# A change to a kernel

A Trainium2 kernel in Tile. Each change is traced through the code before it is run; then its result is given, and at the end why.

## The inputs

From the reference program:

~~~python
D_MODEL = 1024
BATCH = 1
SEQ = 256
DEPTH = 2
HEAD_DIM = 64
N_HEADS = D_MODEL // HEAD_DIM
N_HEADS_A = N_HEADS // 2
N_HEADS_B = N_HEADS - N_HEADS_A
WIDTH_A = N_HEADS_A * HEAD_DIM
WIDTH_B = N_HEADS_B * HEAD_DIM
CHUNK = 128
Q_BLOCK = 128
CONV_WIDTH = 3
CONV_DIM = D_MODEL
D_FF = ((8 * D_MODEL // 3 + 127) // 128) * 128
MACARON_WEIGHT = 0.5
N_SUB = 3
N_EVEN = (DEPTH + 1) // 2
N_ODD = DEPTH // 2
EPS = 1e-6
kernel_name = "hybrid_gmlp_stickbreak_shortconv_macaron_adaln"
_drawn_inputs = setup_inputs
def setup_inputs(seed: int = 0) -> dict:
    key = jax.random.key(seed)
    ks = jax.random.split(key, 18)
    f32 = jnp.float32
    D = D_MODEL
    def nrm(k, shape, fan_in):
        return jax.random.normal(k, shape, f32) * (fan_in ** -0.5)
    return {
        "x": jax.random.normal(ks[0], (BATCH, SEQ, D), f32),
        "c": jax.random.normal(ks[1], (BATCH, D), f32),
        "mod_w": nrm(ks[2], (DEPTH, D, 3 * N_SUB * D), D) * 0.5,
        "mod_b": 0.02 * jax.random.normal(ks[3], (DEPTH, 3 * N_SUB * D), f32),
        "norm_g": 1.0 + 0.02 * jax.random.normal(ks[4], (DEPTH, N_SUB, D), f32),
        "ffn_w_gate": nrm(ks[5], (DEPTH, 2, D, D_FF), D),
        "ffn_w_up": nrm(ks[6], (DEPTH, 2, D, D_FF), D),
        "ffn_w_down": nrm(ks[7], (DEPTH, 2, D_FF, D), D_FF),
        "hy_w_in": nrm(ks[8], (N_EVEN, D, 2 * WIDTH_A + 3 * WIDTH_B), D),
        "hy_w_out": nrm(ks[9], (N_EVEN, WIDTH_A + WIDTH_B, D), WIDTH_A + WIDTH_B),
        "gm_vnorm_g": 1.0 + 0.02 * jax.random.normal(ks[10], (N_EVEN, WIDTH_A), f32),
        "gm_w_s": nrm(ks[11], (N_EVEN, N_HEADS_A, CHUNK, CHUNK), CHUNK),
        "gm_b_s": 1.0 + 0.02 * jax.random.normal(ks[12], (N_EVEN, N_HEADS_A, CHUNK), f32),
        "sc_w_in": nrm(ks[13], (N_ODD, D, 3 * CONV_DIM), D),
        "sc_conv_w": nrm(ks[14], (N_ODD, CONV_WIDTH, CONV_DIM), CONV_WIDTH),
        "sc_w_out": nrm(ks[15], (N_ODD, CONV_DIM, D), CONV_DIM),
        "final_norm_g": 1.0 + 0.02 * jax.random.normal(ks[16], (D,), f32),
    }
def setup_inputs(seed=0):
    import zlib
    import numpy as np
    out = dict(_drawn_inputs(seed))
    spreads = {}
    factors = {'norm_g': 3.909, 'gm_vnorm_g': 8.0, 'gm_b_s': 8.0, 'final_norm_g': 2.86}
    for name, (base, spread) in spreads.items():
        noise = np.random.default_rng([zlib.crc32(name.encode()), seed]).standard_normal(out[name].shape)
        drawn = base * np.exp(spread * noise) if base else spread * noise
        out[name] = __import__('jax').numpy.asarray(drawn.astype(out[name].dtype))
    for name, factor in factors.items():
        out[name] = (out[name] * factor).astype(out[name].dtype)
    return out
~~~

## The kernel

This version passes the check below. Parts that the changes do not touch are left out, as marked.

~~~python
from contextlib import ExitStack
import concourse.bass as bass
import concourse.tile as tile
from concourse import mybir
from concourse._compat import with_exitstack
from concourse.masks import make_identity
F32 = mybir.dt.float32
F32R = mybir.dt.float32r
AF = mybir.ActivationFunctionType
ALU = mybir.AluOpType
AX = mybir.AxisListType
P = 128
D = 1024
S = 256
NC = D // P
D_FF = 2816
NFP = D_FF // 256
HD = 64
EPS = 1e-6
NS = 3
XC = S + 2
RAW = 4
HALF = 8
MRAW = 2
LEAD = 5
WARM = (6, 14, 24)
RK = 4
LOW = 3
SLACK = 200.0
AHEAD = 4
class Pace:
    HOP = 120.0
    def __init__(self):
        self.pe = self.dve = self.act = self.pool = self.dma = 0.0
        self.seen = {}
        self.rings = {}
    @staticmethod
    def span(ap):
        pitch = ap.ap[0][0]
        lo = ap.offset % pitch if pitch else ap.offset
        return ap.tensor.name, lo, lo + 1 + sum(abs(st) * (n - 1) for st, n in ap.ap[1:])
    def after(self, engine, ins, outs):
        t = 0.0
        for aps, reads in ((ins, False), (outs, True)):
            for ap in aps:
                name, lo, hi = self.span(ap)
                for (a, b, write, who), when in self.seen.get(name, {}).items():
                    if (write or reads) and a < hi and lo < b:
                        t = max(t, when if who == engine else when + self.HOP)
        return t
    def op(self, engine, cost, ins, outs):
        end = max(getattr(self, engine), self.after(engine, ins, outs)) + cost
        setattr(self, engine, end)
        for aps, write in ((ins, False), (outs, True)):
            for ap in aps:
                name, lo, hi = self.span(ap)
                self.seen.setdefault(name, {})[(lo, hi, write, engine)] = end
        return end
    def put(self, ap, when):
        name, lo, hi = self.span(ap)
        self.seen.setdefault(name, {})[(lo, hi, True, "")] = when
    def last(self, ap):
        return max(self.seen.get(ap.tensor.name, {"": 0.0}).values())
    def ring(self, key, bufs, ap):
        r = self.rings.setdefault(key, [])
        if len(r) >= bufs:
            self.put(ap, self.last(r[-bufs]))
        r.append(ap)
@with_exitstack
def trunk(ctx: ExitStack, tc: tile.TileContext, x, c, mod_w, cols,
# ... lines 71 to 73 left out
    const = ctx.enter_context(tc.tile_pool(name="const", bufs=1))
    rawp = ctx.enter_context(tc.tile_pool(name="raw", bufs=RAW))
    mrawp = ctx.enter_context(tc.tile_pool(name="mraw", bufs=MRAW))
    hip = ctx.enter_context(tc.tile_pool(name="hi", bufs=HALF))
    lop = ctx.enter_context(tc.tile_pool(name="lo", bufs=HALF))
    work = ctx.enter_context(tc.tile_pool(name="work", bufs=2))
    mix = ctx.enter_context(tc.tile_pool(name="mix", bufs=1))
    psg = ctx.enter_context(tc.tile_pool(name="psg", bufs=4, space=bass.MemoryType.PSUM))
    psd = ctx.enter_context(tc.tile_pool(name="psd", bufs=4, space=bass.MemoryType.PSUM))
    ctx.enter_context(tc.manual_schedule())
    clk = Pace()
    def free(ap):
        n = 1
        for d in ap.shape[1:]:
            n *= d
        return n
    def new(pool, tag, name, bufs, shape=(P, S), dtype=F32):
        t = pool.tile(list(shape), dtype, tag=tag, name=name, bufs=bufs)
        clk.ring((id(pool), tag), bufs, t)
        return t
    def gbank(name):
        return new(psg, "g", name, 4, (P, 512))
    def dbank(name):
        return new(psd, "d", name, 4, (P, 512))
    def mm(out_, lhsT, rhs, start, stop):
        n = free(rhs)
        clk.op("pe", max(109.0, n / 2.4 + 2.4) if rhs.dtype == F32R else max(215.0, n / 0.6), [lhsT, rhs], [out_])
        return nc.tensor.matmul(out=out_, lhsT=lhsT, rhs=rhs, start=start, stop=stop, skip_group_check=True)
    def tp(out_, in_, idn):
        clk.op("pe", 110.0, [in_, idn], [out_])
        nc.tensor.transpose(out=out_, in_=in_, identity=idn)
    state = {"on": False, "filling": False}
    def fill_dve(ins, outs):
        if not state["on"] or state["filling"]:
# ... lines 108 to 110 left out
        while True:
# ... lines 112 to 115 left out
            else:
                break
        state["filling"] = False
    def fill_act(ins, outs):
        if not state["on"] or state["filling"]:
            return
        state["filling"] = True
        t = clk.after("act", ins, outs) + 100
        while can_h() and hi_start() + 950 <= t:
            split_hi()
        state["filling"] = False
    def aps(*xs):
        return [x for x in xs if hasattr(x, "tensor")]
    def tt(out_, a, b, op):
        fill_dve([a, b], [out_])
        nc.vector.tensor_tensor(out=out_, in0=a, in1=b, op=op)
        return clk.op("dve", free(out_) / 0.96 + 70, [a, b], [out_])
    def ts(out_, a, s1, s2, op0, op1=None):
        kw = dict(op1=op1) if op1 is not None else {}
        fill_dve(aps(a, s1, s2), [out_])
        nc.vector.tensor_scalar(out=out_, in0=a, scalar1=s1, scalar2=s2, op0=op0, **kw)
        return clk.op("dve", free(out_) / 1.92 + 75, aps(a, s1, s2), [out_])
    def stt(out_, a, s, b, op0, op1):
        fill_dve(aps(a, s, b), [out_])
        nc.vector.scalar_tensor_tensor(out=out_, in0=a, scalar=s, in1=b, op0=op0, op1=op1)
        return clk.op("dve", free(out_) / 0.96 + 130, aps(a, s, b), [out_])
    def copy_v(out_, in_):
        fill_dve([in_], [out_])
        nc.vector.tensor_copy(out=out_, in_=in_)
        return clk.op("dve", free(out_) / 0.96 + 70, [in_], [out_])
    def dot_v(src, dst, scale, init):
        ins = [src, cond] + aps(scale, init)
        fill_dve(ins, [dst, src])
        nc.vector.tensor_tensor_reduce(out=src, in0=src, in1=cond, scale=scale, scalar=init, op0=ALU.mult,
                                       op1=ALU.add, accum_out=dst)
        return clk.op("dve", free(src) / 0.96 + 130, ins, [dst, src])
    def sum_v(out_, in_):
        fill_dve([in_], [out_])
        nc.vector.tensor_reduce(out=out_, in_=in_, axis=AX.X, op=ALU.add)
        return clk.op("dve", free(in_) / 0.96 + 70, [in_], [out_])
    def act(out_, in_, func, **kw):
        extra = aps(kw.get("bias"), kw.get("scale"), kw.get("accum_out"))
        fill_act([in_] + extra, [out_])
        nc.scalar.activation(out=out_, in_=in_, func=func, **kw)
        return clk.op("act", free(out_) * 0.833 + 92 * (1 + len(extra)), [in_] + extra, [out_])
    def cp(out_, in_):
        fill_act([in_], [out_])
        nc.scalar.copy(out=out_, in_=in_)
        return clk.op("act", free(out_) * 0.833 + 92, [in_], [out_])
    def mul(out_, in_, m):
        fill_act([in_] + aps(m), [out_])
        nc.scalar.mul(out=out_, in_=in_, mul=m)
        return clk.op("act", free(out_) * 0.833 + 185, [in_] + aps(m), [out_])
    def table(name):
        clk.act += 1285.0
        nc.scalar.preload_act_table_set(name)
    def mul_p(out_, a, b):
        nc.gpsimd.tensor_tensor(out=out_, in0=a, in1=b, op=ALU.mult)
        return clk.op("pool", free(out_) * 2.0 + 100, [a, b], [out_])
    def keep_if(t, pattern, cmp, mult=-1):
        nc.gpsimd.affine_select(out=t, in_=t, pattern=pattern, base=0, channel_multiplier=mult, compare_op=cmp,
                                fill=0.0)
        return clk.op("pool", free(t) * 1.0 + 110, [t], [t])
    rows_c = const.tile([8, P], F32, name="rows_c")
    nc.sync.dma_start(out=rows_c, in_=c.rearrange("b (r p) -> (b r) p", p=P))
    xT = const.tile([P, NC, S], F32, name="xT")
    for i in range(2):
        nc.sync.dma_start(out=xT[:, 4 * i:4 * i + 4, :], in_=x[:, 4 * i:4 * i + 4, :])
        clk.put(xT[:, 4 * i:4 * i + 4, :], 3600.0 + 1300 * i)
    G0, FG, CW, VG, MB = 0, 48, 56, 80, 84
    cols_sb = const.tile([P, 228], F32, name="cols_sb")
    nc.sync.dma_start(out=cols_sb, in_=cols)
    clk.put(cols_sb, 5500.0)
    cols_a = cols_sb[:, 0:MB]
    cols_b = cols_sb[:, MB:MB + 144].rearrange("p (l r) -> p l r", l=2)
    clk.put(rows_c, 2300.0)
    clk.dma = 5500.0
    ident = const.tile([P, P], F32, name="ident")
    make_identity(nc, ident)
    ones = const.tile([P, 1], F32, name="ones")
    nc.vector.memset(ones, 1.0)
    eps_t = const.tile([P, 1], F32, name="eps_t")
    nc.vector.memset(eps_t, EPS)
    mean_w = const.tile([P, P], F32, name="mean_w")
    nc.gpsimd.memset(mean_w, 1.0 / D)
    neg1 = const.tile([P, P], F32, name="neg1")
    nc.gpsimd.memset(neg1, -1.0)
    negtri = const.tile([P, P], F32, name="negtri")
    nc.gpsimd.memset(negtri, -1.0)
    keep_if(negtri, [[-1, P]], ALU.is_ge, 1)
    cond = const.tile([P, D], F32, name="cond")
    units = []
    order = []
    raws, ready, raw_free = {}, {}, {}
    his, los, h_done = {}, {}, {}
    used = {}
    q = dict(load=0, h=0, l=0, take=0)
    left = {}
    def add_unit(name, pieces, width=1024):
        units.append((name, pieces))
        left[len(units) - 1] = 2
        return len(units) - 1, width
    def add_halves(*us):
        for half in range(2):
            for u, width in us:
                order.append((u, half, width))
    def colunit(w, c0, name):
        return add_unit(name, [(0, 2048, 8, w[:, c0:c0 + 256].rearrange("(k p) n -> p k n", p=P))])
    def rowunit(w, r0, name):
        return add_unit(name, [(0, 2048, 2, w[r0:r0 + 256, :].rearrange("(k p) n -> p k n", p=P))])
    def load():
        u = q["load"]
        name, pieces = units[u]
        raw = new(rawp, "raw", "w_" + name, RAW, (P, 2048))
        for c0, n, k, src in pieces:
            dst = raw[:, c0:c0 + n]
            nc.sync.dma_start(out=dst if k is None else dst.rearrange("p (k n) -> p k n", k=k), in_=src)
            clk.dma = max(clk.dma, clk.last(raw) if raw.tensor.name in clk.seen else 0.0) + n * 1.42
        raws[u], ready[u] = raw, clk.dma + 2000.0
        clk.put(raw, ready[u])
        q["load"] += 1
    def can_load():
        u = q["load"]
        return u < len(units) and (u < RAW or u - RAW in raw_free)
    slots = {}
    extra = {"on": False, "end": 0, "held": 0}
    def slot():
        busy = {k for j, k in slots.items() if j not in used}
        n = HALF + 2 if extra["on"] and q["h"] < extra["end"] else HALF - extra["held"]
        last = {}
        for j, k in slots.items():
            last[k] = max(last.get(k, 0.0), used.get(j, 0.0))
        free_ = [(last.get(k, 0.0), k) for k in range(n) if k not in busy]
        return min(free_) if free_ else None
    def can_h():
        j = q["h"]
        return j < len(order) and order[j][0] in raws and j - q["l"] < 3 and slot() is not None
    def hi_start():
        j = q["h"]
        return max(clk.act, ready[order[j][0]], slot()[0] + clk.HOP)
    def half_tile(j, name, lo):
        k = slots[j]
        if k < HALF:
            return new(lop if lo else hip, "lo" if lo else "hi", name, HALF, (P, 1024), F32R)
        return new(mix, (("qT", "kT"), ("wsT", "vb"))[k - HALF][lo], name, 1, (P, 1024), F32R)
    def split_hi():
        j = q["h"]
        u, half, width = order[j]
        slots[j] = slot()[1]
        hi = half_tile(j, f"h_{units[u][0]}_{half}", 0)[:, 0:width]
        h_done[j] = cp(hi, raws[u][:, half * width:(half + 1) * width])
        his[j] = hi
        q["h"] += 1
    def can_l():
        return q["l"] < q["h"]
    def lo_start():
        return max(clk.dve, h_done[q["l"]] + clk.HOP)
    def split_lo():
        j = q["l"]
        u, half, width = order[j]
        lo = half_tile(j, f"l_{units[u][0]}_{half}", 1)[:, 0:width]
        tt(lo, raws[u][:, half * width:(half + 1) * width], his[j].bitcast(F32), ALU.subtract)
        los[j] = lo
        left[u] -= 1
        if left[u] == 0:
            raw_free[u] = clk.dve
            del raws[u]
        q["l"] += 1
    def take():
        j = q["take"]
        q["take"] += 1
        while q["l"] <= j:
            while can_load():
                load()
            if can_h() and q["h"] <= j:
                split_hi()
            else:
                split_lo()
        return j, his.pop(j), los.pop(j)
    mod_cols = {}
    mod_units = [(l, v) for l in range(2) for v in range(9) if l or v > 1]
# ... lines 297 to 299 left out
    def mod_load():
        i = mq["load"]
        l, v = mod_units[i // 4]
        part = i % 4
        raw = new(mrawp, "mraw", f"mw{l}{v}{part}", MRAW, (P, 2, D))
        nc.sync.dma_start(out=raw, in_=mod_w[l, v, 2 * part:2 * part + 2].rearrange("c p k -> p c k"))
        clk.dma = max(clk.dma, clk.last(raw) if raw.tensor.name in clk.seen else 0.0) + 2600.0
        mod_loaded.append((raw, clk.dma + 2000.0))
        clk.put(raw, clk.dma + 2000.0)
        mq["load"] += 1
    def can_mod_load():
        return mq["load"] < 4 * len(mod_units) and (mq["load"] < MRAW or (mq["load"] - MRAW) in mraw_free)
    def can_mod():
        return mq["step"] // 2 < len(mod_loaded)
    def mod_ready():
        return mod_loaded[mq["step"] // 2][1]
    def mod_step():
# ... lines 317 to 319 left out
        if chunk == 0:
            mod_cols[(l, v)] = const.tile([P, NC], F32, name=f"mod{l}{v}")
# ... lines 322 to 334 left out
    def mod_g(l, v):
        g = G0 + (l * 3 + v // 3) * 8
        return cols_a[:, g:g + 8]
    def mod_need(l, v):
        while mq["step"] < 8 * (mod_units.index((l, v)) + 1):
            mod_step()
    deferred = []
    def defer(t, fn):
        i = len(deferred)
        while i and deferred[i - 1][0] > t:
            i -= 1
        deferred.insert(i, (t, fn))
    def run_deferred(force=False):
        while deferred and (force or deferred[0][0] <= clk.pe):
            if state["on"] and can_l() and q["l"] - q["take"] < LOW and lo_start() <= clk.dve + SLACK:
                split_lo()
            else:
                deferred.pop(0)[1]()
    def pump(mods=True):
        run_deferred()
# ... lines 355 to 370 left out
    def mm3(o, wh, wl, xh, xl, start):
        mm(o, wh, xh, start, False)
        mm(o, wh, xl, False, False)
        mm(o, wl, xh, False, True)
    def enter(l, sub):
        mod_need(l, 3 * sub + 1)
        hh = new(mix, "hh", f"hh{l}{sub}", 1, (P, NC, XC), F32R)
        hl = new(mix, "hl", f"hl{l}{sub}", 1, (P, NC, XC), F32R)
        sh = mod_cols[(l, 3 * sub)].unsqueeze(2).to_broadcast([P, NC, 2])
        cp(hh[:, :, S:XC], sh)
        tt(hl[:, :, S:XC], sh, hh[:, :, S:XC].bitcast(F32), ALU.subtract)
        state["h"] = (hh, hl)
        state["a"] = mod_cols[(l, 3 * sub + 1)]
    def scaled_hi(dt):
        hh, hl = state["h"]
        a = state["a"][:, dt:dt + 1]
        mul(hh[:, dt, 0:S], xT[:, dt, :], a)
    def scaled_lo(dt):
        hh, hl = state["h"]
        a = state["a"][:, dt:dt + 1]
        stt(hl[:, dt, 0:S], xT[:, dt, :], a, hh[:, dt, 0:S].bitcast(F32), ALU.mult, ALU.subtract)
    def square(k):
        sq = new(work, "sq", f"sq{k}", 2, (P, 2, S))
        act(sq, xT[:, 2 * k:2 * k + 2, :], AF.Square)
        state["sq", k] = sq
    def square_sum(k):
        if k == 1:
            state["acc"] = new(work, "e1", "sqacc", 4, (P, 2, S))
            tt(state["acc"], state["sq", 0], state["sq", 1], ALU.add)
        elif k > 1:
            acc, sq = state["acc"], state["sq", k]
            if k == 2:
                tt(acc, acc, sq, ALU.add)
                tt(acc[:, 0], acc[:, 0], acc[:, 1], ALU.add)
            else:
                tt(sq[:, 0], sq[:, 0], sq[:, 1], ALU.add)
                tt(acc[:, 0], acc[:, 0], sq[:, 0], ALU.add)
    def newton(ms, y0, out_, m, eps=0.0):
        stt(m, ms, eps, y0, ALU.add, ALU.mult)
        stt(m, m, -0.5, y0, ALU.mult, ALU.mult)
        stt(out_, m, 1.5, y0, ALU.add, ALU.mult)
    def rstd(name):
        pr = dbank("pr_" + name)
        o = pr[:, 0:S]
        mm(o, mean_w, state["acc"][:, 0, :], True, True)
        y0 = new(work, "e1", "y0_" + name, 4)
        m = new(work, "e1", "m_" + name, 4)
        r = new(work, "e1", "r_" + name, 4)
        act(y0, o, AF.Ln, bias=eps_t[:, 0:1])
        t = act(y0, y0, AF.Exp, scale=-0.5)
        defer(t, lambda: newton(o, y0, r, m, EPS))
        return r
    def modulate(l, sub, r, dc, t1s):
        hh, hl = state["h"]
        a = mod_cols[(l, 3 * sub + 1)]
        sh = mod_cols[(l, 3 * sub)]
        for d in (dc, dc + 1):
            if d < NC:
                t1s[d] = new(work, "t1", f"t1{l}{sub}{d}", 4)
                stt(t1s[d], xT[:, d, :], a[:, d:d + 1], r, ALU.mult, ALU.mult)
                act(hh[:, d, 0:S], t1s[d], AF.Identity, bias=sh[:, d:d + 1])
        for d in (dc - 2, dc - 1):
            if d >= 0:
                stt(hl[:, d, 0:S], t1s[d], sh[:, d:d + 1], hh[:, d, 0:S].bitcast(F32), ALU.add, ALU.subtract)
    def unfold(ps, r, name):
        col = new(work, "col", "col" + name, 4, (P, 1))
        copy_v(col, ps[:, S:S + 1])
        t = new(work, "t1", "unf" + name, 4)
        tt(t, ps[:, 0:S], r, ALU.mult)
        return t, col
# ... lines 441 to 456 left out
    def proj_entry(name, l, sub):
# ... lines 458 to 470 left out
        return ps, r
    def down_steps(banks, operand, first):
        ah, al = operand()
        for k in range(2):
            j, wh, wl = take()
            for dt in range(NC):
                mm3(banks[dt // 2][:, (dt % 2) * S:(dt % 2 + 1) * S], wh[:, dt * P:(dt + 1) * P],
                    wl[:, dt * P:(dt + 1) * P], ah[:, k, :], al[:, k, :], first and k == 0 and dt % 2 == 0)
                if dt == 3:
                    pump()
                if dt < NC - 1:
                    yield
            used[j] = clk.pe
            pump()
            yield
    def down(banks, ah, al, first):
        for _ in down_steps(banks, lambda: (ah, al), first):
            pass
    def down_last(banks, ah, al, g, hi, lo):
        parts = [take() for _ in range(2)]
        for b in range(4):
            dts = (2 * b, 2 * b + 1)
            def change(dt, b=b):
                stt(xT[:, dt, :], banks[b][:, (dt % 2) * S:(dt % 2 + 1) * S], g[:, dt:dt + 1], xT[:, dt, :],
                    ALU.mult, ALU.add)
# ... lines 496 to 502 left out
            def update(b=b, dts=dts):
                for dt in dts:
                    change(dt, b)
                if lo is None:
                    hi(b)
                    return
                square(b)
                for dt in dts:
                    hi(dt)
            def finish(b=b):
                square_sum(b)
                for dt in (2 * b, 2 * b + 1):
                    lo(dt)
            defer(clk.pe, update)
            if lo is not None:
                defer(clk.pe + 1400, finish)
            if b == 3:
                for part in parts:
                    used[part[0]] = clk.pe
            pump(mods=False)
    def split_act(src, name):
        ah = new(work, "ah", "ah" + name, 4, (P, 2, S), F32R)
        al = new(work, "al", "al" + name, 4, (P, 2, S), F32R)
        t = cp(ah, src)
        defer(t, lambda: tt(al, src, ah.bitcast(F32), ALU.subtract))
        return ah, al
    def ffn_order(l, i, n0):
        wg, wu, wd = ffn_w_gate[l, i], ffn_w_up[l, i], ffn_w_down[l, i]
        for kind, n in ffn_plan(n0):
            if kind == "gu":
                add_halves(colunit(wg, n * 256, f"g{l}{i}_{n}"), colunit(wu, n * 256, f"u{l}{i}_{n}"))
            else:
                add_halves(rowunit(wd, n * 256, f"d{l}{i}_{n}"))
    def ffn_plan(n0):
        done = 0
        for fp in range(n0, NFP):
            yield "gu", fp
            if fp >= max(n0, 1) + 1:
                for _ in range(min(2, fp - 1 - done)):
                    yield "d", done
                    done += 1
        while done < NFP:
            yield "d", done
            done += 1
    def ffn(l, i, nxt, begun=None):
        sub = 2 * i
        n0 = 0 if begun is None else NS
        acts = {}
        def swiglu_act(t, fp, gates, ups, wait=0.0):
            act_t = new(work, "act", "act" + t, 2, (P, 2, S))
            sgs = []
            def silus():
                for j in range(2):
                    sg = new(work, "sg", f"sg{t}_{j}", 2)
                    src, b = gates(j)
                    t_sg = act(sg, src, AF.Silu, bias=b)
                    sgs.append(sg)
                defer(t_sg, muls)
            def muls():
                for j in range(2):
                    src, col = ups(j)
                    if col is None:
                        tt(act_t[:, j, :], src, sgs[j], ALU.mult)
                    else:
                        stt(act_t[:, j, :], src, col, sgs[j], ALU.add, ALU.mult)
                acts[fp] = split_act(act_t, t)
            defer(clk.pe + wait, silus)
        for fp in range(n0):
            swiglu_act(f"{l}{i}_{fp}", fp, lambda j, fp=fp: (begun[2 * fp + j][:, 0:S], 0.0),
                       lambda j, fp=fp: (begun[2 * fp + j][:, S:2 * S], None), 2600.0 * fp)
        banks = None
        for kind, n in ffn_plan(n0):
            t = f"{l}{i}_{n}"
            if kind == "gu" and n == 0:
                ps, r = proj_entry("pe" + t, l, sub)
                table("silu_and_others")
                def gates(j, ps=ps, r=r, t=t):
                    u, col = unfold(ps[0][j], r, f"g{t}{j}")
                    return u, col[:, 0:1]
                def ups(j, ps=ps, r=r, t=t):
                    u, col = unfold(ps[1][j], r, f"u{t}{j}")
                    return u, col[:, 0:1]
                swiglu_act(t, n, gates, ups)
            elif kind == "gu":
                bank = dbank if n == max(n0, 1) else gbank
                pa = [bank(f"pf{t}_{j}") for j in range(2)]
                proj(2, [[(pa[0][:, 0:S], True), (pa[1][:, 0:S], True)],
                         [(pa[0][:, S:2 * S], False), (pa[1][:, S:2 * S], False)]])
                swiglu_act(t, n, lambda j, pa=pa: (pa[j][:, 0:S], 0.0), lambda j, pa=pa: (pa[j][:, S:2 * S], None))
                if n == NFP - 1:
                    defer(clk.pe, lambda: table("natural_log_exp_and_others"))
            else:
                while n not in acts:
                    run_deferred(True)
                if banks is None:
                    banks = [dbank(f"pd{l}{i}_{b}") for b in range(4)]
                if n < NFP - 1:
                    down(banks, *acts[n], n == 0)
                else:
                    run_deferred(True)
                    mod_need(l, 3 * sub + 2)
                    hi, lo = nxt()
                    down_last(banks, *acts[n], mod_cols[(l, 3 * sub + 2)], hi, lo)
    def hybrid_order():
        w_in, w_out = hy_w_in[0], hy_w_out[0]
        def rows4(c0, part, name):
            return add_unit(name, [(0, 2048, 4, w_in[part * 512:(part + 1) * 512, c0:c0 + 512].rearrange(
                "(k p) n -> p k n", p=P))])
        add_halves(colunit(w_in, 1024, "q0"), colunit(w_in, 1536, "k0"))
        add_halves(colunit(w_in, 1280, "q1"))
        add_halves(colunit(w_in, 1792, "k1"))
        for c0, name in ((512, "v"), (2048, "vb")):
            for part in range(2):
                add_halves(rows4(c0, part, f"{name}{part}"))
        for j in range(2):
            add_halves(colunit(w_in, 256 * j, f"uu{j}"))
        for j in (2, 3, 0, 1):
            add_halves(rowunit(w_out, 256 * j, f"ho{j}"))
    def hybrid(nxt):
        hh, hl = state["h"]
        extra["held"] = 1
        ps0, r = proj_entry("peh", 0, 1)
        def proj_t(ps, width):
            outs = [(ps[:, 0:S], True), (ps[:, S:2 * S], False)]
            parts = None
            for k0 in range(0, NC, width):
                parts = proj(1, [outs], S, range(k0, k0 + width), parts)
                yield
        def proj_n(ps):
            for quarter in range(4):
                j, wh, wl = take()
                for k in range(2):
                    kc = quarter * 2 + k
                    for t in range(2):
                        xh = hh[:, kc, t * P:(t + 1) * P]
                        xl = hl[:, kc, t * P:(t + 1) * P]
                        w1 = wh[:, k * 512:(k + 1) * 512]
                        w2 = wl[:, k * 512:(k + 1) * 512]
                        mm(ps[t], xh, w1, kc == 0, False)
                        mm(ps[t], xh, w2, False, False)
                        mm(ps[t], xl, w1, False, kc == 7)
                    if k == 1:
                        used[j] = clk.pe
                    pump()
                    yield
        def run(gen):
            for _ in gen:
                pass
        qT = new(mix, "qT", "qT", 1, (P, 4, S))
        kT = new(mix, "kT", "kT", 1, (P, 4, S))
        def first_qk():
            for j in range(2):
                u, col = unfold(ps0[0][j], r, f"q{j}")
                ts(qT[:, j, :], u, col[:, 0:1], HD ** -0.5, ALU.add, ALU.mult)
                u, col = unfold(ps0[1][j], r, f"k{j}")
                ts(kT[:, j, :], u, col[:, 0:1], None, ALU.add)
        defer(clk.pe + 4000, first_qk)
        psq = dbank("pq1")
        run(proj_t(psq, 4))
        defer(clk.pe, lambda: act(qT[:, 2:4, :], psq.rearrange("p (j s) -> p j s", j=2), AF.Copy,
                                  scale=HD ** -0.5))
        psk = dbank("pk1")
        run(proj_t(psk, 4))
        defer(clk.pe, lambda: cp(kT[:, 2:4, :], psk.rearrange("p (j s) -> p j s", j=2)))
        wsT = new(mix, "wsT", "wsT", 1, (P, 8, P))
        nc.sync.dma_start(out=wsT, in_=gm_w_s)
        keep_if(wsT, [[0, 8], [1, P]], ALU.is_ge)
        bs_bc = mix.tile([P, 4, P], F32, tag="bs_bc", name="bs_bc")
        bsv = gm_b_s[0].rearrange("(j e) t -> e j t", e=2)
        for e in range(2):
            nc.sync.dma_start(out=bs_bc[64 * e:64 * e + 64, :, :], in_=bsv[e:e + 1].to_broadcast([64, 4, P]))
        v = new(hip, "hi", "v", HALF, (P, 2, 512), F32R).bitcast(F32)
        uT = new(lop, "lo", "uT", HALF, (P, 4, S), F32R).bitcast(F32)
        vs = mix.tile([P, 16], F32, tag="vs", name="vs")
        vl = mix.tile([P, 16], F32, tag="vl", name="vl")
        vy = mix.tile([P, 16], F32, tag="vy", name="vy")
        def gelu_v(pv):
            table("gelu_and_others")
            for t in range(2):
                act(v[:, t, :], pv[t], AF.Gelu)
            vq = [new(work, "e1", f"vq{t}", 4, (P, 512)) for t in range(2)]
            for t in range(2):
                act(vq[t], v[:, t, :], AF.Square)
            t_v = clk.act
            table("natural_log_exp_and_others")
            def norm_v():
                for t in range(2):
                    sum_v(vs[:, 8 * t:8 * t + 8], vq[t].rearrange("p (h d) -> p h d", d=HD))
                ts(vs, vs, 1.0 / HD, EPS, ALU.mult, ALU.add)
                act(vl, vs, AF.Ln)
                defer(act(vy, vl, AF.Exp, scale=-0.5), scale_v)
            def scale_v():
                newton(vs, vy, vl, vs)
                for t in range(2):
                    v3 = v[:, t, :].rearrange("p (h d) -> p h d", d=HD)
                    tt(v3, v3, vl[:, 8 * t:8 * t + 8].to_broadcast([P, 8, HD]), ALU.mult)
            defer(t_v, norm_v)
        pv = [dbank(f"pv{t}") for t in range(2)]
        run(proj_n(pv))
        defer(clk.pe, lambda: gelu_v(pv))
        vb = new(mix, "vb", "vb", 1, (P, 2, 512))
        def fills():
            pvb = [dbank(f"pvb{t}") for t in range(2)]
            yield from proj_n(pvb)
            for t in range(2):
                defer(clk.pe, lambda t=t: cp(vb[:, t, :], pvb[t]))
            for j in range(2):
                pu = dbank(f"pu{j}")
                yield from proj_t(pu, 2)
                defer(clk.pe, lambda j=j, pu=pu: cp(uT[:, 2 * j:2 * j + 2, :],
                                                    pu.rearrange("p (j s) -> p j s", j=2)))
        filler = fills()
        def fill(n):
            for _ in range(n):
                next(filler, None)
        zs, ws, pys, yb = {}, {}, {}, []
        def diag(t):
            tv = t[:, 0:256].rearrange("p (b t) -> p b t", b=2)
            keep_if(tv, [[0, 2], [1, P]], ALU.is_gt)
        def scores(h):
            z = gbank(f"z{h}")
            r0 = 64 * (h % 2)
            qs = qT[r0:r0 + 64, h // 2, :]
            ks = kT[r0:r0 + 64, h // 2, :]
            for i, (s, t) in enumerate(((0, 0), (1, 1), (0, 1))):
                mm(z[:, i * P:(i + 1) * P], ks[:, s * P:(s + 1) * P], qs[:, t * P:(t + 1) * P], i == 0, True)
            zz = z[:, 0:384]
            sp = new(work, "e1", f"sp{h}", 4, (P, 384))
            def chain():
                act(sp, zz, AF.Abs)
                act(sp, sp, AF.Exp, scale=-1.0)
                defer(act(sp, sp, AF.Ln, bias=1.0), softplus)
            def softplus():
                stt(sp, zz, 0.0, sp, ALU.max, ALU.add)
                diag(sp)
                zs[h] = (z, sp)
            defer(clk.pe, chain)
        def tails(h):
            while h not in zs:
                run_deferred(True)
            z, sp = zs.pop(h)
            zz = z[:, 0:384]
            mm(zz, negtri, sp, False, False)
            mm(z[:, 256:384], neg1, sp[:, 128:256], False, True)
            w = new(work, "ah", f"w{h}", 4, (P, 384), F32R).bitcast(F32)
            def weights():
                act(w, zz, AF.Exp)
                diag(w)
                ws[h] = w
            defer(clk.pe, weights)
        def values(h):
            while h not in ws:
                run_deferred(True)
            w = ws.pop(h)
            hp, r0 = h // 2, 64 * (h % 2)
            if h % 2 == 0:
                pys[hp] = (dbank if hp < 2 else gbank)(f"py{hp}")
            py = pys[hp]
            for i, (s, t, src) in enumerate(((0, 0, 0), (0, 1, 2), (1, 1, 1))):
                mm(py[r0:r0 + 64, t * P:(t + 1) * P], vb[:, s, h * HD:(h + 1) * HD], w[:, src * P:(src + 1) * P],
                   i == 0, i == 2)
            if h % 2 == 1:
                if hp % 2 == 0:
                    ah = new(work, "ah", f"yh{hp}", 4, (P, 2, S), F32R)
                    al = new(work, "al", f"yl{hp}", 4, (P, 2, S), F32R)
                    yb.append((ah, al))
                ah, al = yb[-1]
                def keep():
                    defer(cp(ah[:, hp % 2, :], py[:, 0:S]), keep_lo)
                def keep_lo():
                    tt(al[:, hp % 2, :], py[:, 0:S], ah[:, hp % 2, :].bitcast(F32), ALU.subtract)
                defer(clk.pe, keep)
        yas = [new(work, "act", f"ya{j}", 2, (P, 2, S)) for j in range(2)]
        def gating(j):
            pg = dbank(f"pg{j}")
            for i in range(2):
                hp = 2 * j + i
                for e in range(2):
                    for n in range(2):
                        h = 2 * hp + e
                        mm(pg[64 * e:64 * e + 64, i * S + n * P:i * S + (n + 1) * P], v[:, n, h * HD:(h + 1) * HD],
                           wsT[:, h, :], i == 0 and n == 0, True)
            def keep():
                for i in range(2):
                    hp = 2 * j + i
                    bb = bs_bc[:, hp, :].unsqueeze(1).to_broadcast([P, 2, P])
                    stt(yas[j][:, i, :].rearrange("p (n t) -> p n t", n=2),
                        pg[:, i * S:(i + 1) * S].rearrange("p (n t) -> p n t", n=2),
                        cols_a[:, VG + hp:VG + hp + 1], bb, ALU.mult, ALU.add)
            defer(clk.pe, keep)
        split_a = {}
        def gelu_u():
            table("gelu_and_others")
            act(uT, uT, AF.Gelu)
            t_u = clk.act
            table("natural_log_exp_and_others")
            def keep():
                for j in range(2):
                    tt(yas[j], yas[j], uT[:, 2 * j:2 * j + 2, :], ALU.mult)
                    split_a[j] = split_act(yas[j], f"ya{j}")
                    used["v"] = clk.dve
            defer(t_u, keep)
        banks = []
        out_b = None
        for i in range(11):
            if i < 8:
                scores(i)
            fill((3, 3, 2, 1, 2, 1, 2, 1, 1, 1, 1)[i])
            if 0 <= i - 2 < 8:
                tails(i - 2)
            if i == 9:
                defer(clk.pe, gelu_u)
            if i in (5, 6):
                gating(i - 5)
            if i >= 7:
                if i == 7:
                    run(filler)
                    run_deferred(True)
                    banks += [dbank(f"pdh_{b}") for b in range(4)]
                    out_b = down_steps(banks, lambda: yb[0], True)
                for _ in range(4):
                    next(out_b, None)
            if 0 <= i - 3 < 8:
                values(i - 3)
        run(out_b)
        run_deferred(True)
        down(banks, *yb[1], False)
        while 1 not in split_a:
            run_deferred(True)
        extra["end"] = len(order)
        down(banks, *split_a[0], False)
        run_deferred(True)
        mod_need(0, 5)
        hi, lo = nxt()
        down_last(banks, *split_a[1], mod_cols[(0, 5)], hi, lo)
    def conv_order():
        w_in, w_out = sc_w_in[0], sc_w_out[0]
        for j in range(4):
            add_halves(colunit(w_in, 1024 + 256 * j, f"cc{j}"), colunit(w_in, 2048 + 256 * j, f"cx{j}"))
            add_halves(colunit(w_in, 256 * j, f"cb{j}"))
            if j >= 1:
                add_halves(rowunit(w_out, 256 * (j - 1), f"co{j - 1}"))
        add_halves(rowunit(w_out, 768, "co3"))
    def conv(nxt):
        banks = None
        acts = {}
        for j in range(4):
            if j == 0:
                pa, r = proj_entry("pec", 1, 1)
                bank = dbank
            else:
                pa = [gbank(f"pc{j}_{i}") for i in range(2)]
                proj(2, [[(pa[0][:, 0:S], True), (pa[1][:, 0:S], True)],
                         [(pa[0][:, S:2 * S], False), (pa[1][:, S:2 * S], False)]])
                bank = gbank
            y = new(work, "act", f"cy{j}", 2, (P, 2, S))
            def gate_c(j=j, pa=pa, y=y):
                cgs = []
                for i in range(2):
                    cg = new(work, "sg", f"cg{j}_{i}", 2)
                    if j == 0:
                        u, col = unfold(pa[0][i], r, f"c{i}")
                        act(cg, u, AF.Identity, bias=col[:, 0:1])
                    else:
                        cp(cg, pa[i][:, 0:S])
                    cgs.append(cg)
                for i in range(2):
                    dt = 2 * j + i
                    p = new(work, "t1", f"cp{j}_{i}", 4, (P, XC))
                    nc.vector.memset(p[:, 0:2], 0.0)
                    clk.op("dve", 70.0, [], [p[:, 0:2]])
                    if j == 0:
                        u, col = unfold(pa[1][i], r, f"x{i}")
                        stt(p[:, 2:S + 2], u, col[:, 0:1], cgs[i], ALU.add, ALU.mult)
                    else:
                        tt(p[:, 2:S + 2], pa[i][:, S:2 * S], cgs[i], ALU.mult)
                    yi = y[:, i, :]
                    def cw(k):
                        return cols_a[:, CW + 8 * k + dt:CW + 8 * k + dt + 1]
                    ts(yi, p[:, 0:S], cw(0), None, ALU.mult)
                    for k in (1, 2):
                        stt(yi, p[:, k:k + S], cw(k), yi, ALU.mult, ALU.add)
            defer(clk.pe + (4000 if j == 0 else 0), gate_c)
            pb = bank(f"pcb{j}")
            proj(1, [[(pb[:, 0:S], True), (pb[:, S:2 * S], False)]])
            def gate_b(j=j, pb=pb, y=y):
                tt(y, y, pb.rearrange("p (i s) -> p i s", i=2), ALU.mult)
                acts[j] = split_act(y, f"c{j}")
            defer(clk.pe, gate_b)
            if j >= 1:
                while j - 1 not in acts:
                    run_deferred(True)
                if banks is None:
                    banks = [dbank(f"pdc_{b}") for b in range(4)]
                down(banks, *acts[j - 1], j == 1)
        run_deferred(True)
        mod_need(1, 5)
        hi, lo = nxt()
        down_last(banks, *acts[3], mod_cols[(1, 5)], hi, lo)
    def begin(l, sub):
        enter(l, sub)
        return scaled_hi, scaled_lo
    def final():
        state["final"] = [new(mix, tag, tag + "_fin", 1, (P, NC, XC)) for tag in ("hh", "hl")]
        return final_hi, None
    def final_hi(b):
        xg, sq = state["final"]
        def gain(dt, on_act):
            col = cols_a[:, FG + dt:FG + dt + 1]
            if on_act:
                mul(xg[:, dt, 0:S], xT[:, dt, :], col)
            else:
                ts(xg[:, dt, 0:S], xT[:, dt, :], col, None, ALU.mult)
        if b == 3:
            for dt in (6, 7):
                act(sq[:, dt, 0:S], xT[:, dt, :], AF.Square)
                gain(dt - 2, False)
            for dt in (6, 7):
                gain(dt, True)
            return
        act(sq[:, 2 * b:2 * b + 2, 0:S], xT[:, 2 * b:2 * b + 2, :], AF.Square)
        if b < 2:
            for dt in (2 * b, 2 * b + 1):
                gain(dt, True)
        if b > 0:
            o = sq[:, 2 * b - 2, 0:S]
            tt(o, o, sq[:, 2 * b - 1, 0:S], ALU.add)
    ncol = NS * 256
    start_units = [add_unit(f"s{dc}", [(i * ncol, ncol, None, w[0, 0, dc * P:(dc + 1) * P, 0:ncol])
# ... lines 932 to 941 left out
    def start_mod(dc):
# ... lines 943 to 945 left out
        elif dc == MRAW:
            parts = [new(mix, tag, f"mws{dc}" + tag, 1, (P, D)) for tag in ("wsT", "vb")]
        else:
            pool, tag = (hip, "hi") if dc % 2 else (lop, "lo")
            parts = [new(pool, tag, f"mws{dc}_{v}", HALF, (P, D), F32R).bitcast(F32) for v in range(2)]
        for v in (1, 0):
            nc.sync.dma_start(out=parts[v], in_=mod_w[0, v, dc])
# ... lines 953 to 960 left out
    table("natural_log_exp_and_others")
    pw = dbank("pt_warm")
    def warm(n):
        for i in range(n):
            tp(pw[:, 0:P], ident, ident)
    ce = const.tile([8, P], F32, name="ce")
    act(ce, rows_c, AF.Exp, scale=-1.0)
    sel = new(hip, "hi", "sel", HALF, (P, 1024), F32R).bitcast(F32)[0:8].rearrange("p (r m) -> p r m", r=8)
    copy_v(sel, ident[0:8, 0:8].unsqueeze(2).to_broadcast([8, 8, P]))
    ts(ce, ce, 1.0, None, ALU.add)
    nc.vector.reciprocal(ce, ce)
    clk.op("dve", 120.0, [ce], [ce])
# ... lines 973 to 992 left out
    y0, m0, r0 = (new(work, "e1", name, 4) for name in ("y0_start", "m_start", "r_start"))
# ... lines 994 to 996 left out
    def prepare(l):
        bv = cols_b[:, l, :].rearrange("p (s v r) -> p s v r", s=3, v=3)
        gv = cols_a[:, G0 + 24 * l:G0 + 24 * l + 24].rearrange("p (s r) -> p s r", s=3)
        lo_s = 1 - l
        stt(bv[:, lo_s:, 1], bv[:, lo_s:, 1], 1.0, gv[:, lo_s:], ALU.add, ALU.mult)
        for sub in (0, 2):
            ts(bv[:, sub, 2], bv[:, sub, 2], 0.5, None, ALU.mult)
    newton(pr, y0, r0, m0, EPS)
    xnT = [mix.tile([P, 4, S], F32, tag=tag, name="xn" + tag) for tag in ("qT", "kT")]
# ... lines 1006 to 1014 left out
    m_sh = const.tile([P, NC], F32, name="mod00")
    m_a = const.tile([P, NC], F32, name="mod01")
    mod_cols[(0, 0)], mod_cols[(0, 1)] = m_sh, m_a
    def start_col(dc, v):
        one = slice(dc, dc + 1)
        if v:
            dot_v(mws[dc][1], m_a[:, one], cols_a[:, G0 + dc:G0 + dc + 1], cols_b[:, 0, 8 + dc:9 + dc])
        else:
            dot_v(mws[dc][0], m_sh[:, one], 1.0, cols_b[:, 0, one])
    def start_h(dc):
        one = slice(dc, dc + 1)
        t1 = new(work, "t1", f"t1s{dc}", 4)
        act(t1, xnT[dc // 4][:, dc % 4, :], AF.Identity, scale=m_a[:, one], bias=m_sh[:, one])
        cp(hh[:, dc, 0:S], t1)
        return t1
# ... lines 1030 to 1080 left out
    xg, sq = state["final"]
# ... lines 1082 to 1090 left out
    fm = const.tile([P, 2], F32, name="fm")
    fy = const.tile([P, 2], F32, name="fy")
    fr = const.tile([P, 2], F32, name="fr")
# ... lines 1094 to 1108 left out
_OUTS = [((1, 256, 1024), 'float32')]
def _laid_out(i):
    import numpy as np
    def rows(*names):
        return [np.reshape(i[n], (-1, P)) for n in names]
# ... lines 1114 to 1123 left out
def kernel(**inputs):
# ... lines 1125 to 1131 left out
    for name, laid in _laid_out({k: _np.asarray(v) for k, v in inputs.items()}).items():
        a = _np.ascontiguousarray(laid)
        arrays[f"in_{name}_dram"] = a
        args.append(nc.dram_tensor(f"in_{name}_dram", a.shape, _mybir.dt.from_np(a.dtype), kind="ExternalInput").ap())
    for i, (shape, dtype) in enumerate(_OUTS):
        dt = _mybir.dt.from_np(_np.dtype(dtype))
        args.append(nc.dram_tensor(f"out_{i}_dram", shape, dt, kind="ExternalOutput").ap())
# ... lines 1139 to 1143 left out
~~~

## The check

Each version is built for the chip and then run in the instruction-level simulator with its race detector on. The run must end, and the outputs must be finite and agree with the reference within bounds. A version can fail by a data race, a semaphore race, a deadlock, NaN or inf, wrong values, a read of memory that it has not written, or a refusal by the build. The simulator fills memory that was never written with NaN and refuses most reads of bytes that still belong to an earlier tile. Tile gives a tile its slot at its first write; tiles of one tag take their slots in the order in which the code first writes them, while other ready work may be reordered; a deadlock over slots is found when the kernel is built. The race detector takes semaphore waits and drains, with what follows from them, as order. Queue order serves between TensorE's matmuls and transposes, except in the row-tile case below; on another engine it does not order a compute instruction's write after an earlier compute instruction's read, whatever the distance. It also counts as data races, when nothing orders them, two engines on one PSUM bank and 32-partition quadrant, reads included; two matmuls from different row tiles of one tiling mode into one bank and quadrant; and two Pool instructions in which different Q7 cores both read or both write the same 16 partitions, the cores being counted from each operand's start partition. A wait on an engine's compute instruction covers its earlier compute instructions. Most reads of SBUF or PSUM bytes last written under another tensor's name are refused, padding included.

## Change 1, to the kernel above

~~~diff
--- before.py
+++ after.py
@@ -198,11 +198,13 @@
     nc.vector.memset(eps_t, EPS)
     mean_w = const.tile([P, P], F32, name="mean_w")
     nc.gpsimd.memset(mean_w, 1.0 / D)
-    neg1 = const.tile([P, P], F32, name="neg1")
-    nc.gpsimd.memset(neg1, -1.0)
-    negtri = const.tile([P, P], F32, name="negtri")
-    nc.gpsimd.memset(negtri, -1.0)
-    keep_if(negtri, [[-1, P]], ALU.is_ge, 1)
+    neg1 = const.tile([P, P], F32R, name="neg1")
+    negtri = const.tile([P, P], F32R, name="negtri")
+    minus = new(lop, "lo", "minus", HALF, (P, 1024), F32R).bitcast(F32)[:, 0:P]
+    nc.gpsimd.memset(minus, -1.0)
+    nc.gpsimd.tensor_copy(out=neg1, in_=minus)
+    keep_if(minus, [[-1, P]], ALU.is_ge, 1)
+    nc.gpsimd.tensor_copy(out=negtri, in_=minus)
     cond = const.tile([P, D], F32, name="cond")
     units = []
     order = []
@@ -650,12 +652,21 @@
                 pass
         qT = new(mix, "qT", "qT", 1, (P, 4, S))
         kT = new(mix, "kT", "kT", 1, (P, 4, S))
+        kT1 = [new(work, "al", f"kT1{k}", 4, (P, 2, S), F32R).bitcast(F32) for k in range(2)]
+        kTs = [[kT[:, 2 * k:2 * k + 2, :] for k in range(2)], kT1]
+        heads = [slice(64 * e, 64 * e + 64) for e in range(2)]
+        for e in range(2):
+            for k in range(2):
+                zeros = kTs[e][k][heads[1 - e]]
+                nc.gpsimd.memset(zeros, 0.0)
+                clk.op("pool", 600.0, [], [zeros])
         def first_qk():
             for j in range(2):
                 u, col = unfold(ps0[0][j], r, f"q{j}")
                 ts(qT[:, j, :], u, col[:, 0:1], HD ** -0.5, ALU.add, ALU.mult)
                 u, col = unfold(ps0[1][j], r, f"k{j}")
-                ts(kT[:, j, :], u, col[:, 0:1], None, ALU.add)
+                for e in range(2):
+                    ts(kTs[e][0][heads[e], j, :], u[heads[e]], col[heads[e], 0:1], None, ALU.add)
         defer(clk.pe + 4000, first_qk)
         psq = dbank("pq1")
         run(proj_t(psq, 4))
@@ -663,7 +674,10 @@
                                   scale=HD ** -0.5))
         psk = dbank("pk1")
         run(proj_t(psk, 4))
-        defer(clk.pe, lambda: cp(kT[:, 2:4, :], psk.rearrange("p (j s) -> p j s", j=2)))
+        def second_k():
+            for e in range(2):
+                cp(kTs[e][1][heads[e]], psk[heads[e]].rearrange("p (j s) -> p j s", j=2))
+        defer(clk.pe, second_k)
         wsT = new(mix, "wsT", "wsT", 1, (P, 8, P))
         nc.sync.dma_start(out=wsT, in_=gm_w_s)
         keep_if(wsT, [[0, 8], [1, P]], ALU.is_ge)
@@ -718,12 +732,11 @@
         zs, ws, pys, yb = {}, {}, {}, []
         def diag(t):
             tv = t[:, 0:256].rearrange("p (b t) -> p b t", b=2)
-            keep_if(tv, [[0, 2], [1, P]], ALU.is_gt)
+            return keep_if(tv, [[0, 2], [1, P]], ALU.is_gt)
         def scores(h):
             z = gbank(f"z{h}")
-            r0 = 64 * (h % 2)
-            qs = qT[r0:r0 + 64, h // 2, :]
-            ks = kT[r0:r0 + 64, h // 2, :]
+            qs = qT[:, h // 2, :]
+            ks = kTs[h % 2][h // 4][:, h // 2 % 2, :]
             for i, (s, t) in enumerate(((0, 0), (1, 1), (0, 1))):
                 mm(z[:, i * P:(i + 1) * P], ks[:, s * P:(s + 1) * P], qs[:, t * P:(t + 1) * P], i == 0, True)
             zz = z[:, 0:384]
@@ -734,17 +747,24 @@
                 defer(act(sp, sp, AF.Ln, bias=1.0), softplus)
             def softplus():
                 stt(sp, zz, 0.0, sp, ALU.max, ALU.add)
-                diag(sp)
-                zs[h] = (z, sp)
+                defer(diag(sp), halves)
+            def halves():
+                sh = new(work, "sq", f"sh{h}", 2, (P, 384), F32R)
+                def rest():
+                    sl = new(work, "sl", f"sl{h}", 2, (P, 384), F32R)
+                    tt(sl, sp, sh.bitcast(F32), ALU.subtract)
+                    zs[h] = (z, sp, sh, sl)
+                defer(cp(sh, sp), rest)
             defer(clk.pe, chain)
         def tails(h):
             while h not in zs:
                 run_deferred(True)
-            z, sp = zs.pop(h)
+            z, sp, sh, sl = zs.pop(h)
             zz = z[:, 0:384]
-            mm(zz, negtri, sp, False, False)
-            mm(z[:, 256:384], neg1, sp[:, 128:256], False, True)
-            w = new(work, "ah", f"w{h}", 4, (P, 384), F32R).bitcast(F32)
+            for part in (sh, sl):
+                mm(zz, negtri, part, False, False)
+                mm(z[:, 256:384], neg1, part[:, 128:256], False, part is sl)
+            w = sp
             def weights():
                 act(w, zz, AF.Exp)
                 diag(w)
@@ -754,12 +774,12 @@
             while h not in ws:
                 run_deferred(True)
             w = ws.pop(h)
-            hp, r0 = h // 2, 64 * (h % 2)
+            hp, c0 = h // 2, S * (h % 2)
             if h % 2 == 0:
                 pys[hp] = (dbank if hp < 2 else gbank)(f"py{hp}")
             py = pys[hp]
             for i, (s, t, src) in enumerate(((0, 0, 0), (0, 1, 2), (1, 1, 1))):
-                mm(py[r0:r0 + 64, t * P:(t + 1) * P], vb[:, s, h * HD:(h + 1) * HD], w[:, src * P:(src + 1) * P],
+                mm(py[:, c0 + t * P:c0 + (t + 1) * P], vb[:, s, hp * P:(hp + 1) * P], w[:, src * P:(src + 1) * P],
                    i == 0, i == 2)
             if h % 2 == 1:
                 if hp % 2 == 0:
@@ -768,9 +788,13 @@
                     yb.append((ah, al))
                 ah, al = yb[-1]
                 def keep():
-                    defer(cp(ah[:, hp % 2, :], py[:, 0:S]), keep_lo)
+                    for e in range(2):
+                        t_h = cp(ah[heads[e], hp % 2, :], py[heads[e], e * S:(e + 1) * S])
+                    defer(t_h, keep_lo)
                 def keep_lo():
-                    tt(al[:, hp % 2, :], py[:, 0:S], ah[:, hp % 2, :].bitcast(F32), ALU.subtract)
+                    for e in range(2):
+                        tt(al[heads[e], hp % 2, :], py[heads[e], e * S:(e + 1) * S],
+                           ah[heads[e], hp % 2, :].bitcast(F32), ALU.subtract)
                 defer(clk.pe, keep)
         yas = [new(work, "act", f"ya{j}", 2, (P, 2, S)) for j in range(2)]
         def gating(j):
@@ -804,26 +828,30 @@
             defer(t_u, keep)
         banks = []
         out_b = None
+        def beside(n):
+            if out_b is None:
+                fill(n)
+            else:
+                for _ in range(3 * n):
+                    next(out_b, None)
         for i in range(11):
+            if i == 8:
+                run(filler)
+                run_deferred(True)
+                banks += [dbank(f"pdh_{b}") for b in range(4)]
+                out_b = down_steps(banks, lambda: yb[0], True)
+            beside((0, 0, 1, 1, 1, 1, 1, 1, 2, 2, 2)[i])
+            if 0 <= i - 3 < 8:
+                values(i - 3)
+            if i in (5, 6):
+                gating(i - 5)
             if i < 8:
                 scores(i)
-            fill((3, 3, 2, 1, 2, 1, 2, 1, 1, 1, 1)[i])
+            if i == 9:
+                defer(clk.pe, gelu_u)
+            beside((3, 3, 1, 1, 1, 1, 0, 0, 0, 0, 0)[i])
             if 0 <= i - 2 < 8:
                 tails(i - 2)
-            if i == 9:
-                defer(clk.pe, gelu_u)
-            if i in (5, 6):
-                gating(i - 5)
-            if i >= 7:
-                if i == 7:
-                    run(filler)
-                    run_deferred(True)
-                    banks += [dbank(f"pdh_{b}") for b in range(4)]
-                    out_b = down_steps(banks, lambda: yb[0], True)
-                for _ in range(4):
-                    next(out_b, None)
-            if 0 <= i - 3 < 8:
-                values(i - 3)
         run(out_b)
         run_deferred(True)
         down(banks, *yb[1], False)
~~~

### Trace

1. Hunks in order.
- H1: `neg1`, `negtri` become F32R and are copied on GpSimd from `minus`, a new tile of tag "lo".
- H2: two `kT1` tiles of tag "al"; `kTs` holds keys per head parity; four GpSimd memsets of 64 partitions; `first_qk` writes keys by halves.
- H3: `second_k` copies `psk` by partition halves.
- H4: `diag` returns a time; `scores` contracts over 128 partitions.
- H5: `sp` is split into `sh` (tag "sq") and `sl` (new tag "sl", bufs 2); `tails` uses four F32R matmuls; `w = sp` (tag "e1").
- H6: `values` writes all 128 partitions of `py` at column `c0 = S * (h % 2)`.
- H7: `keep` and `keep_lo` read diagonal blocks of `py`.
- H8: the loop is reordered; `out_b` starts at i == 8.

2. H1, producers. `minus` is filled with -1, copied to `neg1`, masked, then copied to `negtri`. Each Pool operand starts at partition 0 with 128 partitions, so each core keeps its own 16, and Tile orders the read of `minus` before the mask. F32R operands are written through F32R outputs, as `hi` is by `cp`. Whether GpSimd may write F32R, the Trainium skill does not say. The values -1 and 0 are exact. `minus` has no reader after the second copy, so its "lo" slot is released early.

3. H2, the memsets. For e=0, `kT[64:128, 0:2]` and `kT[64:128, 2:4]` are zeroed; for e=1, `kT1[0][0:64]` and `kT1[1][0:64]`. Do two instructions put different cores on the same 16 partitions? The two on `kT` both start at partition 64 and the two on `kT1` at partition 0, with 64 partitions each, so among the four none do. These tiles have no other Pool access; the pairs with Pool writes to other tiles, such as `keep_if(wsT, ...)`, are not traced here. The first write to `kT` now comes before `first_qk`; it waits only for `xnT` or an earlier half tile of tag "kT", read by matmuls that were already emitted. The other halves are written by `ts(kTs[e][0][heads[e], j, :], ...)` and `cp(kTs[e][1][heads[e]], psk[heads[e]]...)`, so every byte is written under its name. `u[heads[e]]` and `col[heads[e], 0:1]` start at the same partition.

4. Tag "al", four slots. During the loop it holds `kT10`, `kT11`, `yl0`, `yl2`. The later `alya0` and `alya1` need the `kT1` slots. `kT1[0]` is last read by scores(3), `kT1[1]` by scores(7) at i=7; `gelu_u` is deferred at i=9, after both. The ring turns without a cycle.

5. H4, indices. h=0: `kTs[0][0][:, 0]`, chunk 0. h=3: `kTs[1][0][:, 1]`, chunk 1, partitions 64–127 live. h=6: `kTs[0][1][:, 1]` = `kT[:, 3]`. h=7: `kT1[1][:, 1]`. The zeros cancel the other head's rows of `qT`, which are finite, so the scores are unchanged.

6. H5, `tails`. All four matmuls have start False and add onto `z`, whose bits were set by `scores` (one start at i == 0, disjoint columns afterwards). The sum is negtri·(sh+sl) plus neg1·(sh+sl)[128:256], the former expression. `act(w, zz, AF.Exp)` overwrites `sp` after `cp(sh, sp)` and `tt(sl, sp, ...)`, since `zs[h]` is set only inside `rest`. With bufs 2, `sh{h}` reuses the slot of `sh{h-2}`: at trip i, scores(i) precedes tails(i-2), so could halves(i) be emitted first? It lies three deferrals deep with later times than rest(i-2), and only `beside` pumps between. The order depends on `Pace` times and on `pump`, which is partly left out.

7. Tag "e1", four slots. `sp{h}` now lives until values(h) at i = h+3, which precedes scores(h+3), so the live set at trip 3 is `sp1`, `sp2`, `sp3` after `sp0`. `vq0` and `vq1` are made in `gelu_v`, deferred before the loop and therefore ahead of chain(0); `norm_v` frees them. `sp4` needs the slot of `sp0`, freed at i=3. This closes.

8. H6, accumulation flags. The Trainium skill, "PSUM — Partial Sum Buffer", states that a start clears the written-bits, not the data, of the whole bank on the quadrants written. Head h even: columns 0:128 start; 128:256 overwrite with clear bits, then accumulate. Head h odd: its start at columns 256:384 clears all bits, but the even head's three matmuls have already finished in TensorE order and its data stays. Columns 384:512 overwrite, then accumulate. Output partition m is column `hp*128 + m` of `vb`, so head e is valid at partitions `heads[e]`, columns `e*S:(e+1)*S`, exactly what `keep` reads. `keep_lo` has SBUF input `ah[heads[e]]` beside one PSUM input, and it waits on the ScalarE copies.

9. Tag "g", four banks. Written order: z0..z7 through i=7, then `py2` at values(4), which at i=7 now precedes scores(7): z6, py2, z7, py3. `py2` takes z3's slot (weights(3) run before values(3), i=6). z7 takes z4's (weights(4) forced by values(4)). `py3` at i=9 takes z5's (forced at i=8). No wait points forward.

10. Tag "d" and the filler. `fills` yields 8 + 4 + 4 = 16 times. Trips 0–7 call fill 3, 3, 2, 2, 2, 2, 1, 1 = 16. Calls 1–8 are `proj_n`; call 9, at i=3 before values(0), defers the `vb` copies and starts `pu0`. Is `vb` written before values(0) reads it? The copies are deferred at the current `clk.pe`, and any `pump` runs `run_deferred()`, with `clk.pe` at least that time. The pump inside `proj` is in lines left out. Otherwise `while h not in ws: run_deferred(True)` drains the list when weights(0) is pending. Weights(0) was deferred at the end of i=2 with the same `clk.pe`, no matmul lying between, so either route empties both entries together: a pump that runs weights(0) inside call 9 also runs the copies.

11. Bank order for "d": pvb0, pvb1, pu0, py0, pu1 (call 13, i=5), py1, pg0, pg1, then `banks` at i=8. `pu1` reuses pvb0, `py1` pvb1, and `pg0` and `pg1` take the slots of pu0 (copy deferred at call 13) and py0 (`keep` deferred at i=4). `banks` follows `run_deferred(True)`, which empties the list, including `keep` for `py1` (values(3), i=6). `yb[0]` exists from i=4 and is complete. `yb[1]` is finished by values(7) and the final drain. `out_b` has 16 yields against 18 calls with a default.

12. Space. "sl" adds 2 × 1536 = 3072 bytes per partition; `sh` fits the 2048-byte "sq" slot. The total cannot be formed with tiles left out.

13. Weighing. No printed line gives a certain fault. The open risks, in order, are a build refusal (3 KiB more SBUF, GpSimd writing F32R), a slot cycle on "sq"/"sl" or the early `kT` write, and a Pool core conflict. The riskiest new access is values(0) reading `vb`, closed by the deferred `cp(vb[:, t, :], pvb[t])` running with weights(0). The forecast is a pass.

Verdict before the run: it passes the check (chance of passing: 62 in 100).

### Result

The version passed the check. It also gave the right result on a Trainium2 chip.

## Why change 1 passed

A near version deadlocked:

~~~text
DeadlockException: Deadlock detected!
Tile w7_3419 (needed by I-3439, InstActivation from kernel.py::159) is waiting for a slot of tag 'ah' of pool 'work' (bufs=4); all of that tag's slots are held by ahya0_3432, ahya1_3436, yh0_3103, yh2_3363.
Tile w_u01_1_3483 (needed by I-3484, InstDMACopy from kernel.py::234) is waiting for a slot of tag 'raw' of pool 'raw' (bufs=4); all of that tag's slots are held by w_g01_0_3077, w_g01_1_3320, w_ho1_3071, w_u01_0_3194.
If the tiles on a line above must be live at the same time, raise bufs= for their tag or give some of them another tag.
  line 1167, in kernel: with _tile.TileContext(nc) as tc:
~~~

From that version to this one:

~~~diff
--- before.py
+++ after.py
@@ -741,6 +741,5 @@
                 mm(z[:, i * P:(i + 1) * P], ks[:, s * P:(s + 1) * P], qs[:, t * P:(t + 1) * P], i == 0, True)
             zz = z[:, 0:384]
-            sl = new(work, "e1", f"sp{h}", 4, (P, 384), F32R)
-            sp = sl.bitcast(F32)
+            sp = new(work, "e1", f"sp{h}", 4, (P, 384))
             def chain():
                 act(sp, zz, AF.Abs)
@@ -753,6 +752,7 @@
                 sh = new(work, "sq", f"sh{h}", 2, (P, 384), F32R)
                 def rest():
+                    sl = new(work, "sl", f"sl{h}", 2, (P, 384), F32R)
                     tt(sl, sp, sh.bitcast(F32), ALU.subtract)
-                    zs[h] = (z, sh, sl)
+                    zs[h] = (z, sp, sh, sl)
                 defer(cp(sh, sp), rest)
             defer(clk.pe, chain)
@@ -760,10 +760,10 @@
             while h not in zs:
                 run_deferred(True)
-            z, sh, sl = zs.pop(h)
+            z, sp, sh, sl = zs.pop(h)
             zz = z[:, 0:384]
             for part in (sh, sl):
                 mm(zz, negtri, part, False, False)
                 mm(z[:, 256:384], neg1, part[:, 128:256], False, part is sl)
-            w = new(work, "ah", f"w{h}", 4, (P, 384), F32R).bitcast(F32)
+            w = sp
             def weights():
                 act(w, zz, AF.Exp)
@@ -841,4 +841,5 @@
                 banks += [dbank(f"pdh_{b}") for b in range(4)]
                 out_b = down_steps(banks, lambda: yb[0], True)
+            beside((0, 0, 1, 1, 1, 1, 1, 1, 2, 2, 2)[i])
             if 0 <= i - 3 < 8:
                 values(i - 3)
@@ -849,8 +850,7 @@
             if i == 9:
                 defer(clk.pe, gelu_u)
-            beside(1)
+            beside((3, 3, 1, 1, 1, 1, 0, 0, 0, 0, 0)[i])
             if 0 <= i - 2 < 8:
                 tails(i - 2)
-            beside(1)
         run(out_b)
         run_deferred(True)
~~~

The weak place is tag "ah" of pool `work`, which has four slots. The message shows the rule: a tile waits while live tiles hold every slot of its tag. The check adds that a slot is taken at first write.

In the near version `w{h}` used "ah". At i == 9 `gelu_u` is deferred ahead of `tails(7)`, so `split_act` wrote `ahya0` and `ahya1` before `act(w, zz, AF.Exp)` wrote `w7`. `yh2` is read by `down(banks, *yb[1], False)`, and `ahya0` and `ahya1` are read after it. All three wait on `values(7)`, which needs `w7`. `yh0` was stuck too: two `beside(1)` calls per trip run 12 of the 16 steps of `out_b` in trips 8 and 9, so its last readers are written after `values(7)`. The build found the cycle, and the "raw" line is likely its consequence.

Here `w = sp` takes the weights out of "ah". That leaves `yh0`, `yh2`, `ahya0` and `ahya1`, four tiles in four slots. Also, `beside(2)` before `values` in trips 8 to 10 makes 18 calls, so `out_b` ends before `values(7)`. Either line alone is not run.

The original kernel also kept `w` in "ah". There `tails(7)` came before the deferral of `gelu_u`, and all 16 steps of `out_b` preceded `values(7)`.

The trace in hindsight. One clause of step 6 does not hold. `beside` is not the only code between `scores(i)` and the matmuls of `tails(i - 2)` that can run deferred work, since `while h not in zs: run_deferred(True)` in `tails` empties the whole list when it is entered. The conclusions of the other steps hold. The trace counted tags "al", "e1", "g" and "d" but never "ah", where the near version deadlocked. `w = sp` was examined only for overwrite order (step 6) and its load on "e1" (step 7), and step 13 named the read of `vb` as the riskiest access. Step 7 came nearest to deciding it, and step 11 had the 16 yields against 18 calls without tying them to `yh0`. Steps 6 and 10 rested on the left-out `pump` and `proj`, and step 12 could form no total. The result settles the extra 3072 bytes, the GpSimd F32R writes (also right on the chip), the "sq" and "sl" rings and the early `kT` memsets.

To carry over. When a change reorders a loop with deferred writes, list for every tag the loop uses, including one that a tile leaves, the tiles live at the last trips in first-write order. Check that at least one slot holder's last reader does not sit behind the tile that needs a slot.
